# A change to a kernel

A Trainium2 kernel in Tile for eight cores. Each change is traced through the code before it is run; then its result is given, and at the end why.

## The inputs

From the reference program:

~~~python
D_MODEL = 1024
BATCH = 1
SEQ = 512
DEPTH = 1
SSD_HEADS = 16
SSD_HEAD_DIM = 64
SSD_INNER = SSD_HEADS * SSD_HEAD_DIM
SSD_GROUPS = 2
SSD_STATE = 128
SSD_CONV_DIM = SSD_INNER + 2 * SSD_GROUPS * SSD_STATE
CONV_WIDTH = 4
SSD_CHUNK = 128
ATT_HEADS = 8
ATT_KV_HEADS = 2
ATT_HEAD_DIM = 64
ATT_WIDTH = ATT_HEADS * ATT_HEAD_DIM
IDX_HEADS = 4
IDX_HEAD_DIM = 64
TOPK_MAX = 256
Q_BLOCK = 128
POOL_WINDOWS = (2, 4, 8, 16)
POOL_GROUPS = 4
POOL_GROUP_DIM = 128
POOL_WIDTH = POOL_GROUPS * POOL_GROUP_DIM
N_BRANCH = 3
FFN_HIDDEN = ((8 * D_MODEL // 3 + 255) // 256) * 256
EPS = 1e-6
IN_SIZES = (SSD_INNER, SSD_CONV_DIM, SSD_HEADS, ATT_WIDTH, ATT_KV_HEADS * ATT_HEAD_DIM, ATT_KV_HEADS * ATT_HEAD_DIM, IDX_HEADS * IDX_HEAD_DIM, IDX_HEAD_DIM, IDX_HEADS, POOL_WIDTH, N_BRANCH * D_MODEL)
kernel_name = "hybrid_ssd_dsa_pool_gated_block"
_first_inputs = setup_float32
_narrow_inputs = setup_float32
~~~

The reference program's inputs, by name, type and shape, before any split over the cores:

~~~text
x: bfloat16 [1, 512, 1024]
norm1_w: bfloat16 [1, 1024]
w_in: bfloat16 [1, 1024, 7252]
conv_w: bfloat16 [1, 4, 1536]
conv_b: bfloat16 [1, 1536]
dt_bias: bfloat16 [1, 16]
a_log: bfloat16 [1, 16]
d_skip: bfloat16 [1, 16]
ssd_norm_w: bfloat16 [1, 1024]
pool_w: bfloat16 [1, 4, 128, 128]
pool_scale: bfloat16 [1, 512]
w_up_ssd: bfloat16 [1, 1024, 1024]
w_up_attn: bfloat16 [1, 512, 1024]
w_up_pool: bfloat16 [1, 512, 1024]
w_out: bfloat16 [1, 1024, 1024]
norm2_w: bfloat16 [1, 1024]
w_ffn_in: bfloat16 [1, 1024, 5632]
w_ffn_out: bfloat16 [1, 2816, 1024]
final_norm_w: bfloat16 [1024]
~~~

## The kernel

This version passes the check below. Parts that the changes do not touch are left out, as marked.

~~~python
import concourse.bass as bass
import concourse.tile as tile
from concourse import mybir
F32 = mybir.dt.float32
BF = mybir.dt.bfloat16
ALU = mybir.AluOpType
ACTF = mybir.ActivationFunctionType
AX = mybir.AxisListType
ET = mybir.EngineType
D = 1024
T = 512
EPS = 1e-6
NEG = -1e30
Z0, X0, B0, C0, DT0, Q0, K0, V0, QI0, KI0, WI0, U0, G0 = (
    0, 1024, 2048, 2304, 2560, 2576, 3088, 3216, 3344, 3600, 3664, 3668, 4180)
FH = 2816
FS = FH // 8
MT = ((0, 128), (128, 128), (256, 96))
NB = 10
SEGO = (0, 512, 896, 1152)
def input_shard_spec():
    return {}
def kernel(tc, ins, outs):
    nc = tc.nc
    groups = [list(range(8))]
    x = ins["x"][0]
    w_in = ins["w_in"][0]
    out = outs[0][0]
    mm = nc.tensor.matmul
    vec_, act_, pool_ = nc.vector, nc.scalar, nc.gpsimd
    with (
        tc.manual_schedule(engines={ET.PE, ET.Activation, ET.DVE, ET.Pool, ET.SP}),
        tc.sbuf_pool(name="cst", bufs=1) as cst,
        tc.sbuf_pool(name="wts", bufs=1) as wts,
        tc.sbuf_pool(name="act", bufs=1) as act,
        tc.psum_pool(name="ps", bufs=6) as ps,
        tc.psum_pool(name="pt", bufs=2) as pt,
    ):
        def bank(name, dt=F32, n=512):
            return ps.tile([128, n], dt, name=name, tag="mm")
        def v8(p):
            return p[:].rearrange("p (m q) -> p m q", m=8)
        rG = act.tile([128, 8, 3, 64], BF, name="rG")
        rP = act.tile([128, 8, 64], BF, name="rP")
        rA2 = act.tile([128, 8, 64], BF, name="rA2")
        rE1 = act.tile([128, 3, 8, 64], BF, name="rE1")
        rE2 = act.tile([128, 2, 8, 64], BF, name="rE2")
        with tc.collective(replica_groups=groups, shared_outs=[rG[:], rP[:], rA2[:], rE1[:], rE2[:]], sems=6) as cc:
            sG, sP, sA2, sE1, sKV, sE2 = cc.sems
            def r128(v):
                return v.rearrange("(k p) -> k p", p=128)
            def wsl(c0, n):
                return w_in[:, bass.ds(c0, n)].rearrange("(k p) n -> p k n", p=128)
            chain = []
            def ld(o, i, after=None):
                d = nc.sync.dma_start(out=o, in_=i)
                prev = after if after is not None else (chain[-4] if len(chain) >= 4 else None)
                if prev is not None:
                    tc.add_manual_dep(d.ins, prev.ins.name, mybir.DependencyInfo(mybir.DependencyClass.Sync, mybir.DependencyReason.DATA),
                                      reason="queue depth")
                chain.append(d)
            def wld(name, c0, n, parts=2, after=None):
                t = wts.tile([128, 8, n], BF, name=name)
                src = wsl(c0, n)
                q = 8 // parts
                for i in range(parts):
                    ld(t[:, q * i:q * i + q, :], src[:, q * i:q * i + q, :], after)
                return t
            wqi = wts.tile([128, 8, 324], BF, name="wqi")
            xx = act.tile([128, 4, D], BF, name="xx")
            act_.dma_start(out=xx[:, 0, :], in_=x[0:128, :])
            w1r = cst.tile([8, 128], BF, name="w1r")
            act_.dma_start(out=w1r[:], in_=r128(ins["norm1_w"][0]))
            pid_sp = nc.sync.partition_id()
            pid_g = nc.gpsimd.partition_id()
            ug = pid_sp // 2
            x0 = act.tile([67, D], BF, name="x0")
            nc.sync.dma_start(out=x0[3:67, :], in_=x[bass.ds(pid_sp * 64, 64), :])
            nc.sync.dma_start(out=x0[0:3, :], in_=x[bass.ds((pid_sp + 7) % 8 * 64 + 61, 3), :])
            nc.sync.dma_start(out=xx[:, 1, :], in_=x[128:256, :])
            nc.sync.dma_start(out=wqi[:], in_=wsl(QI0, 324))
            for n in (2, 3):
                nc.sync.dma_start(out=xx[:, n, :], in_=x[128 * n:128 * n + 128, :])
            rows = cst.tile([26, 128], BF, name="rows")
            cw, cb = ins["conv_w"][0], ins["conv_b"]
            for j in range(4):
                nc.sync.dma_start(out=rows[4 + 4 * j:8 + 4 * j, :], in_=cw[j, 1024:1536].rearrange("(t c) -> t c", t=4))
            nc.sync.dma_start(out=rows[21:25, :], in_=cb[0, 1024:1536].rearrange("(t c) -> t c", t=4))
            nc.sync.dma_start(out=rows[0:4, :], in_=cw[:, bass.ds(pid_sp * 128, 128)])
            nc.sync.dma_start(out=rows[20:21, :], in_=cb[:, bass.ds(pid_sp * 128, 128)])
            nc.sync.dma_start(out=rows[25:26, :], in_=ins["pool_scale"][:, bass.ds(ug * 128, 128)])
            wBC = wts.tile([128, 8, 512], BF, name="wBC")
            bcs = wsl(B0, 512)
            for i in range(2):
                ld(wBC[:, 2 * i:2 * i + 2, :], bcs[:, 2 * i:2 * i + 2, :])
            h2 = cst.tile([128, 6], BF, name="h2")
            for i, nm in enumerate(("dt_bias", "a_log", "d_skip")):
                nc.sync.dma_start(out=h2[:, 2 * i:2 * i + 2], in_=ins[nm][:, bass.ds(pid_sp * 2, 2)].to_broadcast([128, 2]))
            zrow = cst.tile([128, T], BF, name="zrow")
            vec_.memset(zrow[:], 0.0)
            epsc = cst.tile([128, 1], F32, name="epsc")
            vec_.memset(epsc[:], EPS)
            oneb = cst.tile([128, 128], BF, name="oneb")
            vec_.memset(oneb[:], 1.0)
            onem = cst.tile([128, 128], BF, name="onem")
            vec_.memset(onem[:], 1.0 / D)
            def rsqrt(o, i, tmp):
                act_.activation(out=tmp, in_=i, func=ACTF.Sqrt, bias=epsc[:i.shape[0]])
                vec_.reciprocal(out=o, in_=tmp)
            def warm(n):
                p = pt.tile([128, T], F32, name="warm", tag="tr")
                for _ in range(n):
                    mm(p[:], lhsT=oneb[:], rhs=zrow[:], start=True, stop=True)
            one_f = cst.tile([128, 128], F32, name="one_f")
            pool_.memset(one_f[:], 1.0)
            idf = cst.tile([128, 128], F32, name="idf")
            pool_.affine_select(out=idf[:], in_=one_f[:], compare_op=ALU.is_equal, fill=0.0, base=0,
                                pattern=[[-1, 128]], channel_multiplier=1)
            idb = cst.tile([128, 128], BF, name="idb")
            pool_.tensor_copy(out=idb[:], in_=idf[:])
            tb = cst.tile([128, 2], F32, name="tb")
            act_.activation(out=tb[:, 0:1], in_=epsc[:], func=ACTF.Sqrt)
            ftab = cst.tile([67, 8], F32, name="ftab")
            pool_.memset(ftab[:], 1.0)
            pool_.memset(ftab[0:3, 0:1], 0.0)
            flag = cst.tile([67, 1], F32, name="flag")
            pool_.tensor_copy(out=flag[:], in_=ftab[:, bass.ds(pid_g, 1)])
            dup = cst.tile([128, 128], BF, name="dup")
            for a in range(2):
                dv = dup[64 * a:64 * a + 64, :].rearrange("k (b c l) -> k c b l", b=4, c=2)
                for b in range(2):
                    pool_.tensor_copy(out=dv[:, b], in_=idf[64 * a:64 * a + 64, 64 * a:64 * a + 64].rearrange("k (b l) -> k b l", b=4))
            qibd = act.tile([128, 2, 128], BF, name="qibd")
            pool_.memset(qibd[:], 0.0)
            which = cst.tile([1, 128], F32, name="which")
            pool_.iota(which[:].rearrange("p (b c l) -> p b c l", b=4, c=2), pattern=[[0, 4], [1, 2], [0, 16]], base=1, channel_multiplier=0,
                       allow_small_or_imprecise_dtypes=True)
            qrow = cst.tile([1, 128], F32, name="qrow")
            pool_.iota(qrow[:].rearrange("p (b c l) -> p b c l", b=4, c=2), pattern=[[16, 4], [0, 2], [1, 16]], base=0, channel_multiplier=0,
                       allow_small_or_imprecise_dtypes=True)
            qtab = cst.tile([1, 8], F32, name="qtab")
            pool_.iota(qtab[:], pattern=[[64, 8]], base=0, channel_multiplier=0, allow_small_or_imprecise_dtypes=True)
            pool_.tensor_scalar(out=qrow[:], in0=qrow[:], scalar1=qtab[:, bass.ds(pid_g, 1)], scalar2=None, op0=ALU.add)
            kpos = cst.tile([128, T], F32, name="kpos")
            pool_.iota(kpos[:], pattern=[[1, T]], base=0, channel_multiplier=0, allow_small_or_imprecise_dtypes=True)
            pows = cst.tile([128, NB], F32, name="pows")
            for i in range(NB):
                vec_.memset(pows[:, i:i + 1], 1.0625 * 3.0 ** -(i + 1))
            warm(8)
            ssq = act.tile([128, 5, 2], F32, name="ssq")
            rstd = act.tile([128, 5], F32, name="rstd")
            rms = act.tile([128, 5], F32, name="rms")
            def sq_act(src, n, c):
                jk = act.tile([128, D], BF, name="jk", tag="segd", bufs=2)
                act_.activation(out=jk[:src.shape[0], :src.shape[1]], in_=src, func=ACTF.Square, scale=1.0 / 32.0, accum_out=ssq[:src.shape[0], n, c:c + 1])
            def sq_vec(src, n, c):
                jk = act.tile([128, D], BF, name="jk", tag="segd", bufs=2)
                return vec_.scalar_tensor_tensor(out=jk[:src.shape[0], :src.shape[1]], in0=src, scalar=1.0 / D, in1=src,
                                          op0=ALU.mult, op1=ALU.mult, accum_out=ssq[:src.shape[0], n, c:c + 1])
            sq_act(x0[:, 0:512], 4, 0)
            sq_vec(x0[:, 512:], 4, 1)
            vec_.tensor_tensor(out=ssq[:67, 4, 0:1], in0=ssq[:67, 4, 0:1], in1=ssq[:67, 4, 1:2], op=ALU.add)
            act_.activation(out=rms[:67, 4:5], in_=ssq[:67, 4, 0:1], func=ACTF.Sqrt, bias=epsc[:67])
            sq_act(xx[:, 0, :], 0, 0)
            sq_act(xx[:, 1, :], 1, 0)
            xop = pt.tile([128, 8, 68], BF, name="xop", tag="tr")
            for k in range(8):
                nc.tensor.transpose(xop[:, k, 0:67], x0[:, k * 128:(k + 1) * 128], idb[:67, :67])
            vps = pt.tile([128, 64], BF, name="vps", tag="tr")
            nc.tensor.transpose(vps[:, 0:8], w1r[:, :], idb[:8, :8])
            w1 = cst.tile([128, 8], F32, name="w1")
            xoT = act.tile([128, 8, 64], BF, name="xoT")
            vec_.reciprocal(out=rstd[:67, 4:5], in_=rms[:67, 4:5])
            x0n = act.tile([67, D], BF, name="x0n", tag="L", bufs=2)
            vec_.tensor_scalar(out=x0n[:], in0=x0[:], scalar1=rstd[:67, 4:5], scalar2=flag[:], op0=ALU.mult, op1=ALU.mult)
            vec_.tensor_copy(out=w1[:], in_=vps[:, 0:8])
            vec_.tensor_copy(out=xoT[:], in_=xop[:, :, 3:67])
            warm(3)
            xwp = pt.tile([128, 8, 68], BF, name="xwp", tag="tr")
            for k in range(8):
                nc.tensor.transpose(xwp[:, k, 0:67], x0n[:, k * 128:(k + 1) * 128], idb[:67, :67])
            warm(1)
            xw = act.tile([128, 8, 68], BF, name="xw")
            for h in range(2):
                sl = slice(4 * h, 4 * h + 4)
                vec_.tensor_tensor(out=xw[:, sl, 0:67], in0=xwp[:, sl, 0:67], in1=w1[:, sl].unsqueeze(2).to_broadcast([128, 4, 67]), op=ALU.mult)
            xo = xw[:, :, 3:67]
            def rst(a):
                sl = slice(2 * a, 2 * a + 2)
                act_.activation(out=rms[:, sl], in_=ssq[:, sl, 0], func=ACTF.Sqrt, bias=epsc[:])
            def scale(a):
                sl = slice(2 * a, 2 * a + 2)
                vec_.reciprocal(out=rstd[:, sl], in_=rms[:, sl])
                for n in (2 * a, 2 * a + 1):
                    vec_.tensor_scalar(out=xx[:, n, :], in0=xx[:, n, :], scalar1=rstd[:, n:n + 1], scalar2=None, op0=ALU.mult)
            rst(0)
            sq_act(xx[:, 2, :], 2, 0)
            sq_act(xx[:, 3, :], 3, 0)
            rst(1)
            sE1t = act.tile([128, 3, 64], BF, name="sE1t")
            e1 = bank("e1")
            for a in range(2):
                for k in range(8):
                    mm(e1[64 * a:64 * a + 64, 0:64], lhsT=wqi[:, k, 256:320], rhs=xo[:, k, :], start=(k == 0), stop=(k == 7))
            e1c = vec_.tensor_copy(out=sE1t[:, 0, :], in_=e1[:, 0:64])
            cc.remote_dma_broadcast_einops(rE1[:, 0], sE1t[:, 0], remote_sem=sE1, repeat="R P F -> S P R F")
            scale(0)
            for i in (2, 3):
# ... lines 209 to 217 left out
            wi = act.tile([128, 2], F32, name="wi")
            vec_.tensor_copy(out=wi[0:64, :], in_=qip[0:64, 128:132:2])
            vec_.tensor_copy(out=wi[64:128, :], in_=qip[64:128, 129:132:2])
            wx = wld("wx", pid_sp * 128 + X0, 128)
            wkv = wts.tile([128, 8, 386], BF, name="wkv")
            ld(wkv[:, :, 256:258], wsl(pid_sp * 2 + DT0, 2))
            for h in range(2):
                ld(wkv[:, 4 * h:4 * h + 4, 258:386], wsl(ug * 128 + U0, 128)[:, 4 * h:4 * h + 4, :])
            for h in range(2):
                ld(wkv[:, 4 * h:4 * h + 4, 0:256], wsl(K0, 256)[:, 4 * h:4 * h + 4, :])
            rows2 = cst.tile([24, 128], BF, name="rows2")
            for i, nm in enumerate((ins["norm2_w"][0], ins["final_norm_w"], ins["ssd_norm_w"][0])):
                nc.sync.dma_start(out=rows2[8 * i:8 * i + 8, :], in_=r128(nm))
            wq = wts.tile([128, 8, 512], BF, name="wq", tag="wq")
            for h in range(4):
                ld(wq[:, 2 * h:2 * h + 2, :], wsl(Q0, 512)[:, 2 * h:2 * h + 2, :])
            wz = wld("wz", pid_sp * 128 + Z0, 128)
            pw = wts.tile([128, 128], BF, name="pw")
            nc.sync.dma_start(out=pw[:], in_=ins["pool_w"][0].rearrange("g c d -> (g c) d")[bass.ds(ug * 128, 128), :])
            wg = wld("wg", pid_sp * 384 + G0, 384, 4)
            wpa = wts.tile([128, 8, D], BF, name="wpa")
            for h in range(4):
# ... lines 240 to 245 left out
            def wfull(name, src):
                t = wts.tile([128, 8, D], BF, name=name)
                for q in range(8):
                    ld(t[:, q, :], src[128 * q:128 * q + 128, :])
                return t
            wus = wfull("wus", ins["w_up_ssd"][0])
            wo = wfull("wo", ins["w_out"][0])
            wfi = wts.tile([128, 8, 2, FS], BF, name="wfi")
            wfo = wts.tile([128, 3, D], BF, name="wfo", tag="wq")
            def ldfi(q, after=None):
                for ab in (1, 0):
                    ld(wfi[:, 4 * q:4 * q + 4, ab, :],
                       ins["w_ffn_in"][0][512 * q:512 * q + 512, bass.ds(pid_sp * FS + ab * FH, FS)].rearrange("(k p) n -> p k n", p=128), after)
            def ldfo(after):
                for i, (o, n) in enumerate(MT):
                    ld(wfo[:n, i, :], ins["w_ffn_out"][0][bass.ds(pid_sp * FS + o, n), :], after)
            ldfi(0)
            ldfi(1)
            xT = act.tile([128, 8, T], BF, name="xT", tag="R8")
            xtp = [ps.tile([128, 2, T], BF, name="xtp", tag="mm") for _ in range(4)]
            warm(2)
            wcp = pt.tile([128, 64], F32, name="wcp", tag="tr")
            mm(wcp[:, 0:1], lhsT=which[0:1, :], rhs=one_f[0:1, 0:1], start=True, stop=True)
            mm(wcp[:, 1:2], lhsT=qrow[0:1, :], rhs=one_f[0:1, 0:1], start=True, stop=True)
            wcol = cst.tile([128, 2], F32, name="wcol")
            act_.copy(out=wcol[:], in_=wcp[:, 0:2])
            cmask = cst.tile([128, 512], BF, name="cmask")
# ... lines 273 to 275 left out
            vps2 = pt.tile([128, 64], BF, name="vps2", tag="tr")
            nc.tensor.transpose(vps2[:, 0:26], rows[:, :], idb[:26, :26])
            vec = cst.tile([128, 26], F32, name="vec")
            act_.copy(out=vec[:], in_=vps2[:, 0:26])
            pad = act.tile([128, T + 3], BF, name="pad")
            pool_.memset(pad[:, 0:3], 0.0)
            diag = act.tile([128, 20, 128], BF, name="diag")
# ... lines 283 to 291 left out
            etp = pt.tile([128, 128], BF, name="etp", tag="tr")
            nc.tensor.transpose(etp[:], dup[:], idb[:])
            et = cst.tile([128, 128], BF, name="et")
# ... lines 295 to 299 left out
            def xev(b):
                for k in (2 * b, 2 * b + 1):
                    if b % 2:
                        act_.activation(out=xT[:, k, :], in_=xtp[b][:, k % 2, :], func=ACTF.Copy, scale=w1[:, k:k + 1])
                    else:
                        vec_.tensor_scalar(out=xT[:, k, :], in0=xtp[b][:, k % 2, :], scalar1=w1[:, k:k + 1], scalar2=None, op0=ALU.mult)
            xev(0)
            xev(1)
            xev(3)
            cc.wait_inc(sE1, 16, acquire=[rE1[:, 0]])
            kiT = rE1[:, 0].rearrange("p r f -> p (r f)")
            rs = []
            for i in range(2):
                sp = bank("sp")
                mm(sp[:], lhsT=qibd[:, i, :], rhs=kiT, start=True, stop=True)
                r = act.tile([128, T], BF, name=f"relu{i}")
                vec_.tensor_scalar(out=r[:], in0=sp[:], scalar1=0.0, scalar2=wi[:, i:i + 1], op0=ALU.max, op1=ALU.mult)
                rs.append(r)
            def proj(w, name, n=128):
                p = bank(name)
                for k in range(8):
                    mm(p[:n, :], lhsT=w(k), rhs=xT[:, k, :], start=(k == 0), stop=(k == 7))
                return p
            sE2t = act.tile([128, 8, 2, 64], BF, name="sE2t")
            def bc(t):
                p = bank("bc")
                for k in range(8):
                    mm(p[:, 0:67], lhsT=wBC[:, k, 128 * t:128 * t + 128], rhs=xw[:, k, 0:67], start=(k == 0), stop=(k == 7))
                bp = act.tile([128, 67], BF, name=f"bp{t}")
                act_.copy(out=bp[:], in_=p[:, 0:67])
                return bp
            def bconv(t, bp):
                p = bank("bcv")
                for j in range(4):
                    mm(p[:, 0:64], lhsT=diag[:, 4 + 4 * j + t, :], rhs=bp[:, j:j + 64], start=(j == 0), stop=(j == 3))
                gsl = slice(4 * (t % 2), 4 * (t % 2) + 4)
                act_.activation(out=sE2t[:, gsl, t // 2, :], in_=p[:, 0:64].unsqueeze(1).to_broadcast([128, 4, 64]), func=ACTF.Silu,
                                bias=vec[:, 21 + t:22 + t])
# ... lines 338 to 340 left out
            score = act.tile([128, T], F32, name="score")
# ... lines 342 to 346 left out
            amask = act.tile([128, T], BF, name="amask")
            def search():
                mnx = act.tile([128, 4], F32, name="mnx")
# ... lines 350 to 353 left out
                stp = act.tile([128, NB], F32, name="stp")
                off = act.tile([128, NB], F32, name="off")
                vec_.tensor_scalar(out=stp[:], in0=pows[:], scalar1=mnx[:, 2:3], scalar2=None, op0=ALU.mult)
                vec_.tensor_scalar(out=off[:], in0=stp[:], scalar1=wcol[:, 0:1], scalar2=None, op0=ALU.mult)
                lo = act.tile([128, NB + 1], F32, name="lo")
                up = act.tile([128, NB + 1], F32, name="up")
                own = act.tile([128, NB + 1], F32, name="own")
                md = act.tile([128, NB + 1], F32, name="md")
                cnt = act.tile([128, NB], F32, name="cnt")
                oth = act.tile([128, NB], F32, name="oth")
# ... lines 364 to 367 left out
                ge = act.tile([128, T], BF, name="ge")
# ... lines 369 to 386 left out
            def tick(n):
                for _ in range(2 * n):
                    next(se, None)
            tri = cst.tile([128, 512], BF, name="tri")
# ... lines 391 to 393 left out
            neg = cst.tile([128, 128], BF, name="neg")
# ... lines 395 to 398 left out
            xdt = act.tile([128, 2, 4, 128], BF, name="xdt")
            pool_.memset(xdt[:], 0.0)
            qbd = act.tile([128, 4, 128], BF, name="qbd")
            pool_.memset(qbd[:], 0.0)
            dcol = act.tile([128, 1], F32, name="dcol")
            pool_.tensor_copy(out=dcol[0:64, :], in_=h2[0:64, 4:5])
            pool_.tensor_copy(out=dcol[64:128, :], in_=h2[64:128, 5:6])
            wins = cst.tile([128, 4], F32, name="wins")
            for i in range(4):
                pool_.memset(wins[:, i:i + 1], float(2 << i))
            win = cst.tile([128, 1], F32, name="win")
            pool_.tensor_copy(out=win[:], in_=wins[:, bass.ds(pid_g // 2, 1)])
            dif = cst.tile([128, 144], F32, name="dif")
            pool_.iota(dif[:], pattern=[[1, 144]], base=0, channel_multiplier=-1, allow_small_or_imprecise_dtypes=True)
            inw = cst.tile([128, 144], F32, name="inw")
# ... lines 414 to 416 left out
            cnts = cst.tile([128, 2], F32, name="cnts")
# ... lines 418 to 420 left out
            pbd = cst.tile([128, 2, 144], BF, name="pbd")
            dcn = cst.tile([128, 128], F32, name="dcn")
# ... lines 423 to 426 left out
            ict = cst.tile([128, 17], F32, name="ict")
# ... lines 428 to 434 left out
            for t in range(2):
                cc.remote_dma_broadcast_einops(rE2[:, t], sE2t[:, :, t, :], remote_sem=sE2, rearrange="R P S F -> S P R F")
            us = act.tile([128, 4, 128], BF, name="us")
            dt = act.tile([128, 4, 2], F32, name="dt")
            vps_ = []
            def du(c):
                vp = bank("vp")
                for k in range(8):
                    mm(vp[:, 0:130], lhsT=xT[:, k, c * 128:(c + 1) * 128], rhs=wkv[:, k, 256:386], start=(k == 0), stop=False)
                mm(vp[:, 0:2], lhsT=idb[:], rhs=h2[:, 0:2], start=False, stop=True)
                vps_.append(vp)
# ... lines 446 to 448 left out
            xs = act.tile([128, T], BF, name="xs")
# ... lines 450 to 455 left out
            ea = act.tile([128, 2], F32, name="ea")
            act_.activation(out=ea[:], in_=h2[:, 2:4], func=ACTF.Exp)
            ah = act.tile([128, 4, 2], BF, name="ah")
# ... lines 459 to 462 left out
            tp = pt.tile([128, T], BF, name="tpx", tag="tr")
            for c in range(4):
                nc.tensor.transpose(tp[:, c * 128:(c + 1) * 128], xs[:, c * 128:(c + 1) * 128], idb[:])
            vps3 = pt.tile([128, 64], BF, name="vps3", tag="tr")
            nc.tensor.transpose(vps3[:, 0:24], rows2[:, :], idb[:24, :24])
            vec2 = cst.tile([128, 24], F32, name="vec2")
            act_.copy(out=vec2[:], in_=vps3[:, 0:24])
            w2h = act.tile([128, 8], F32, name="w2h")
            pool_.tensor_scalar(out=w2h[:], in0=vec2[:, 0:8], scalar1=0.5, scalar2=None, op0=ALU.mult)
            id2 = cst.tile([128, 128], BF, name="id2")
            pool_.tensor_scalar(out=id2[:], in0=idf[:], scalar1=2.0, scalar2=None, op0=ALU.mult)
            xsT = act.tile([128, T], BF, name="xsT")
# ... lines 475 to 493 left out
            for t in (1, 2):
                cc.remote_dma_broadcast_einops(rE1[:, t], sE1t[:, t], remote_sem=sKV, repeat="R P F -> S P R F")
            acp = bank("acp")
            acv = acp[:, 0:8].rearrange("p (c j) -> p c j", c=4)
# ... lines 498 to 501 left out
            nac = act.tile([128, 16], F32, name="nac")
# ... lines 503 to 505 left out
            def seg(j):
                ab = bank("ab")
                for c in range(4):
                    mm(ab[:, 128 * c:], lhsT=ah[:, c, j:j + 1].to_broadcast([128, 128]), rhs=tri[:, :T - 128 * c], start=(c == 0), stop=(c == 3))
                abs_.append(ab)
                ad = bank("ad")
                for c in range(4):
                    mm(ad[:, 128 * c:128 * c + 128], lhsT=ah[:, c, j:j + 1].to_broadcast([128, 128]), rhs=tri[:, 0:128], start=(c == 0), stop=False)
                mm(ad[:].rearrange("p (b l) -> p b l", b=4), lhsT=idb[:], rhs=neg[:].unsqueeze(1).to_broadcast([128, 4, 128]), start=False, stop=True)
                segs.append(ad[:].rearrange("p (b l) -> p b l", b=4))
            def decay(j):
                ab, segd = abs_[j], segs[j]
                L = act.tile([128, 1280], BF, name="L", tag="L", bufs=2)
                for b in range(3):
                    o, n = SEGO[b], T - 128 * b
                    act_.activation(out=L[:, o + 128:o + n], in_=ab[:, 128 * b + 128:], func=ACTF.Exp, scale=-1.0, bias=nacs[:, b, j:j + 1])
                for b in range(4):
                    o = SEGO[b]
                    act_.activation(out=L[:, o:o + 128], in_=segd[:, b, :], func=ACTF.Exp, scale=-1.0, bias=nacl[:, b, j:j + 1])
                Ls.append(L)
            tick(5)
            icr = cst.tile([128, 17], F32, name="icr")
# ... lines 528 to 535 left out
            plb = act.tile([128, T], BF, name="plb")
            act_.activation(out=plb[:, 16:], in_=pp[:, 16:], func=ACTF.Copy, scale=icr[:, 16:17])
            seg(1)
            cc.wait_inc(sE2, 32, acquire=[rE2[:]])
            BT, CT = [rE2[:, t].rearrange("p r f -> p (r f)") for t in range(2)]
            cbt = act.tile([128, 1280], BF, name="cbt")
            cbps = []
            def cb_(bs):
                p = pt.tile([128, T], F32, name="cbp", tag="tr")
                o, w = 0, []
                for b in bs:
                    n = T - 128 * b
                    mm(p[:, o:o + n], lhsT=BT[:, b * 128:(b + 1) * 128], rhs=CT[:, b * 128:], start=True, stop=True)
                    w.append((cbt[:, SEGO[b]:SEGO[b] + n], p[:, o:o + n]))
                    o += n
                for d, s in w:
                    act_.copy(out=d, in_=s)
# ... lines 553 to 555 left out
            th = act.tile([128, T], BF, name="th")
# ... lines 557 to 559 left out
            sGt = act.tile([128, 8, 3, 64], BF, name="sGt")
            def gatep(b):
                return proj(lambda k: wg[:, k, 128 * b:128 * b + 128], "gp")
            def gatee(b, p):
                act_.activation(out=sGt[:, :, b, :], in_=p[:].rearrange("p (s f) -> p s f", s=8), func=ACTF.Tanh, scale=0.5)
            tick(3)
            vec_.tensor_tensor(out=plb[:, 0:16], in0=pp[:, 0:16], in1=icr[:, 0:16], op=ALU.mult)
            sPt = act.tile([128, 8, 64], BF, name="sPt")
            mp = bank("mp")
            mm(mp[:], lhsT=pw[:], rhs=plb[:], start=True, stop=True)
            act_.activation(out=sPt[:], in_=mp[:].rearrange("p (s f) -> p s f", s=8), func=ACTF.Copy, scale=vec[:, 25:26])
            cc.remote_dma_broadcast_einops(rP[:], sPt[:], remote_sem=sP, rearrange="R P S F -> S P R F")
            gp0 = gatep(0)
            gatee(0, gp0)
            sz = act.tile([128, T], BF, name="sz")
            cc.wait_inc(sKV, 32, acquire=[rE1[:, 1:3]])
            kT = rE1[:, 1].rearrange("p r f -> p (r f)")
            att = act.tile([128, 8, T], BF, name="att", tag="xx")
# ... lines 578 to 587 left out
            for i in range(4):
                mx = act.tile([128, 4], F32, name=f"mx{i}")
# ... lines 590 to 594 left out
            vtp = pt.tile([128, T], BF, name="vtp", tag="tr")
            for c in range(4):
                nc.tensor.transpose(vtp[:, c * 128:(c + 1) * 128], rE1[:, 2, 2 * c:2 * c + 2].rearrange("p r f -> p (r f)"), idb[:])
            v2 = act.tile([128, 4, 128], BF, name="v2")
# ... lines 599 to 607 left out
            def prob(i):
                vec_.reciprocal(out=mxs[i][:, 2:3], in_=mxs[i][:, 1:2])
                pn = act.tile([128, T], BF, name=f"pn{i}", tag="pn", bufs=2)
                vec_.tensor_scalar(out=pn[:], in0=prs[i], scalar1=mxs[i][:, 2:3], scalar2=None, op0=ALU.mult)
                tp = pt.tile([128, T], BF, name="tpp", tag="tr")
                for c in range(4):
                    nc.tensor.transpose(tp[:, c * 128:(c + 1) * 128], pn[:, c * 128:(c + 1) * 128], idb[:])
                return tp[:].rearrange("p (c q) -> p c q", c=4)
            gp2 = gatep(2)
            tvs = [prob(0), prob(1)]
            y1 = act.tile([128, T], F32, name="y1")
            vec_.scalar_tensor_tensor(out=y1[:], in0=xs[:], scalar=dcol[:], in1=yp[:], op0=ALU.mult, op1=ALU.add)
            sA2t = act.tile([128, 8, 64], BF, name="sA2t")
            vec_.scalar_tensor_tensor(out=sA2t[:].rearrange("p s f -> p (s f)"), in0=y1[:], scalar=0.5, in1=sz[:], op0=ALU.mult, op1=ALU.mult)
            cc.remote_dma_broadcast_einops(rA2[:], sA2t[:], remote_sem=sA2, rearrange="R P S F -> S P R F")
            gatee(2, gp2)
            cc.remote_dma_broadcast_einops(rG[:].rearrange("p r t f -> p r (t f)"), sGt[:].rearrange("p r t f -> p r (t f)"),
                                           remote_sem=sG, rearrange="R P S F -> S P R F")
            vec_.tensor_copy(out=pT[:, :, 0, :], in_=tvs[0])
            vec_.tensor_copy(out=pT[:, :, 1, :], in_=tvs[1])
            act_.activation(out=tb[:, 1:2], in_=epsc[:], func=ACTF.Sqrt)
            cc.wait_inc(sP, 16, acquire=[rP[:]])
            u1 = bank("u1")
            for m in range(8):
                for k in range(4):
                    mm(v8(u1)[:, m, :], lhsT=wup[:, k, m * 128:(m + 1) * 128], rhs=rP[:, 2 * k, :], start=(k == 0), stop=(k == 3))
            tvs.append(prob(2))
            tvs.append(prob(3))
            cc.wait_inc(sA2, 16, acquire=[rA2[:]])
            nsq = act.tile([128, 8, 64], BF, name="nsq", tag="sq")
            act_.activation(out=nsq[:], in_=rA2[:], func=ACTF.Square)
            act_.copy(out=pT[:, :, 2, :], in_=tvs[2])
            vec_.tensor_copy(out=pT[:, :, 3, :], in_=tvs[3])
            ya = act.tile([128, 4, 64], BF, name="ya")
            def bq(r):
                return r[:].unsqueeze(1).to_broadcast([128, 8, 64])
            def bm(c0):
                return vec2[:, c0:c0 + 8].unsqueeze(2).to_broadcast([128, 8, 64])
            yw = act.tile([128, 8, 64], BF, name="yw")
            pool_.tensor_tensor(out=yw[:], in0=rA2[:], in1=bm(16), op=ALU.mult)
            nyp = bank("nyp")
            for k in range(8):
                mm(nyp[:, 0:64], lhsT=onem[:], rhs=nsq[:, k, :], start=(k == 0), stop=(k == 7))
            ry = act.tile([128, 64], F32, name="ry")
            nya = act.tile([128, 64], F32, name="nya")
            rsqrt(ry[:], nyp[:, 0:64], nya[:])
            u0s = []
            def u0m(h):
                u0 = bank("u0")
                u0v = u0[:, 0:256].rearrange("p (m q) -> p m q", m=4)
                for m in range(4):
                    for k in range(8):
                        mm(u0v[:, m, :], lhsT=wus[:, k, (4 * h + m) * 128:(4 * h + m + 1) * 128], rhs=yw[:, k, :], start=(k == 0), stop=(k == 7))
                u0s.append(u0v)
            u0m(0)
            cc.wait_inc(sG, 16, acquire=[rG[:]])
            gv = rG[:].rearrange("p r t f -> p (r t) f")
            m1 = act.tile([128, 8, 64], F32, name="m1")
            m2 = act.tile([128, 8, 64], F32, name="m2", tag="segd", bufs=2)
            m3 = act.tile([128, 8, 64], F32, name="m3")
            g0 = act.tile([128, 8, 64], F32, name="g0", tag="score")
            mg = act.tile([128, 8, 64], BF, name="mg")
            vec_.scalar_tensor_tensor(out=g0[:], in0=gv[:, 0:8], scalar=1.0, in1=bq(ry), op0=ALU.add, op1=ALU.mult)
            vec_.scalar_tensor_tensor(out=m1[:], in0=gv[:, 16:24], scalar=1.0, in1=v8(u1), op0=ALU.add, op1=ALU.mult)
            ops = [bank("op") for _ in range(2)]
            for i in range(4):
                for c in range(4):
                    mm(ops[i // 2][:, 128 * (i % 2):128 * (i % 2) + 128], lhsT=v2[:, c, :], rhs=pT[:, c, i, :], start=(c == 0), stop=(c == 3))
            for i, f in enumerate((act_.copy, vec_.tensor_copy)):
                for a in range(2):
                    f(out=ya[64 * a:64 * a + 64, 2 * i:2 * i + 2, :],
                      in_=ops[i][64 * a:64 * a + 64, 0:256].rearrange("p (i q) -> p i q", i=2)[:, :, 64 * a:64 * a + 64])
            u0m(1)
            for h in range(2):
                sl = slice(4 * h, 4 * h + 4)
                vec_.tensor_tensor(out=m3[:, sl], in0=u0s[h], in1=g0[:, sl], op=ALU.mult)
                pool_.tensor_tensor(out=m1[:, sl], in0=m1[:, sl], in1=m3[:, sl], op=ALU.add)
            hv = []
            for h in range(2):
                sl = slice(4 * h, 4 * h + 4)
                u2 = bank("u2")
                u2v = u2[:, 0:256].rearrange("p (m q) -> p m q", m=4)
                for m in range(4):
                    for k in range(4):
                        mm(u2v[:, m, :], lhsT=wua[:, k, (4 * h + m) * 128:(4 * h + m + 1) * 128], rhs=ya[:, k, :], start=(k == 0), stop=(k == 3))
                vec_.scalar_tensor_tensor(out=m2[:, sl], in0=gv[:, 8 + 4 * h:12 + 4 * h], scalar=1.0, in1=u2v, op0=ALU.add, op1=ALU.mult)
                vec_.tensor_tensor(out=mg[:, sl], in0=m1[:, sl], in1=m2[:, sl], op=ALU.add)
            for q in range(2):
                hp = bank("hp")
                hv.append(hp[:, 0:256].rearrange("p (m q) -> p m q", m=4))
                mm(hp[:, 0:256], lhsT=id2[:], rhs=xoT[:, 4 * q:4 * q + 4, :].rearrange("p m q -> p (m q)"), start=True, stop=False)
            hT = act.tile([128, 8, 64], F32, name="hT")
            hw = act.tile([128, 8, 64], BF, name="hw")
        rHt = wts.tile([128, 2, 8, 4, 64], BF, name="rHt", tag="wBC")
        rH = [rHt[:, q] for q in range(2)]
        rR = act.tile([128, 8, 64], F32, name="rR", tag="y1")
        rC = [wts.tile([128, 8, 4, 64], BF, name=f"rC{i}", tag=("wg", "wkv")[i]) for i in range(2)]
        rOb = wts.tile([128, 8, 1024], BF, name="rOb", tag="wpa")
        rO = [rOb[0:64, 4 * q:4 * q + 4].rearrange("p a (b c) -> p (a b) c", b=2) for q in range(2)]
        with tc.collective(replica_groups=groups, shared_outs=[rH[0], rH[1], rR[:], rC[0][:], rC[1][:], rO[0], rO[1]], sems=7) as cc:
            sH0, sH1, sR, sC0, sC1, sO0, sO1 = cc.sems
            for kh, q in ((0, 0), (0, 1), (1, 0), (1, 1)):
                for m in range(4):
                    for k in range(4 * kh, 4 * kh + 4):
                        mm(hv[q][:, m, :], lhsT=wo[:, k, (4 * q + m) * 128:(4 * q + m + 1) * 128], rhs=mg[:, k, :],
                           start=False, stop=(k == 7 and m == 3))
            for q in range(2):
                sl = slice(4 * q, 4 * q + 4)
                hs = vec_.tensor_tensor(out=hw[:, sl], in0=hv[q], in1=w2h[:, sl].unsqueeze(2).to_broadcast([128, 4, 64]), op=ALU.mult)
                cc.remote_dma_broadcast_einops(rH[q].rearrange("p r k f -> p r (k f)"), hw[:, sl].rearrange("p k f -> p (k f)"),
                                               remote_sem=(sH0, sH1)[q], repeat="R P F -> S P R F")
            ldfo(hs)
            n2q = act.tile([128, 8, 64], BF, name="n2q", tag="sq")
            n2p = bank("n2p")
            for q in range(2):
                sl = slice(4 * q, 4 * q + 4)
                act_.activation(out=n2q[:, sl], in_=hv[q], func=ACTF.Square, scale=0.5)
            for k in range(8):
                mm(n2p[:, 0:64], lhsT=onem[:], rhs=n2q[:, k, :], start=(k == 0), stop=(k == 7))
            r2 = act.tile([128, 64], F32, name="r2")
            n2a = act.tile([128, 64], F32, name="n2a")
            rsqrt(r2[:], n2p[:, 0:64], n2a[:])
            cc.remote_dma_broadcast_einops(rR[:], r2[:], remote_sem=sR, repeat="R P F -> S P R F")
            for q in range(2):
                sl = slice(4 * q, 4 * q + 4)
                vec_.tensor_scalar(out=hT[:, sl], in0=hv[q], scalar1=0.5, scalar2=None, op0=ALU.mult)
            warm(6)
            act_.activation(out=tb[:, 1:2], in_=epsc[:], func=ACTF.Silu)
            rRf = rR[:].rearrange("p r f -> p (r f)")
            fb = [bank("pab") for _ in range(6)]
            for q in range(2):
                cc.wait_inc((sH0, sH1)[q], 16, acquire=[rH[q]])
                for i, (o, n) in enumerate(MT):
                    for ab in (1, 0):
                        for k in range(4):
                            mm(fb[2 * i + ab][:n, :], lhsT=wfi[:, 4 * q + k, ab, o:o + n], rhs=rH[q][:, :, k, :],
                               start=(q == 0 and k == 0), stop=(q == 1 and k == 3))
            cc.wait_inc(sR, 16, acquire=[rR[:]])
            acts, bns, ans, sls = [], [], [], []
            for i, (o, n) in enumerate(MT):
                bns.append(act.tile([128, T], BF, name=f"bn{i}", tag=f"bn{i}"))
                ans.append(act.tile([128, T], F32, name="an", tag="segd", bufs=2))
                sls.append(act.tile([128, T], BF, name=f"sl{i}", tag="pn", bufs=2))
                acts.append(act.tile([128, T], BF, name=f"ac{i}", tag=f"relu{i}" if i < 2 else "ge"))
            def evb(i):
                o, n = MT[i]
                vec_.tensor_tensor(out=bns[i][:n, :], in0=fb[2 * i + 1][:n, :], in1=rRf[:n, :], op=ALU.mult)
            def eva(i):
                o, n = MT[i]
                vec_.tensor_tensor(out=ans[i][:n, :], in0=fb[2 * i][:n, :], in1=rRf[:n, :], op=ALU.mult)
                act_.activation(out=sls[i][:n, :], in_=ans[i][:n, :], func=ACTF.Silu)
            def prod(i):
                n = MT[i][1]
                vec_.tensor_tensor(out=acts[i][:n, :], in0=sls[i][:n, :], in1=bns[i][:n, :], op=ALU.mult)
            evb(0)
            eva(0)
            evb(1)
            prod(0)
            eva(1)
            evb(2)
            prod(1)
            eva(2)
            prod(2)
            sCb = act.tile([128, 2, 8, 4, 64], BF, name="sCb", tag="R8")
            for q in range(2):
                sCt = sCb[:, q]
                fo = [bank("fo") for _ in range(4)]
                for ii in ((0, 1), (2,)):
                    for m in range(4):
                        for i in ii:
                            o, n = MT[i]
                            mm(fo[m][:], lhsT=wfo[:n, i, (4 * q + m) * 128:(4 * q + m + 1) * 128], rhs=acts[i][:n, :], start=(i == 0), stop=(i == 2))
                for m in range(4):
                    pv = fo[m][:].rearrange("p (s f) -> p s f", s=8)
                    if m % 2:
                        vec_.tensor_copy(out=sCt[:, :, m, :], in_=pv)
                    else:
                        act_.copy(out=sCt[:, :, m, :], in_=pv)
                cc.remote_dma_broadcast_einops(rC[q][:].rearrange("p r k f -> p r (k f)"), sCt.rearrange("p r k f -> p r (k f)"),
                                               remote_sem=(sC0, sC1)[q], rearrange="R P S F -> S P R F")
            act_.activation(out=tb[:, 1:2], in_=epsc[:], func=ACTF.Sqrt)
            h3 = act.tile([128, 8, 64], F32, name="h3", tag="m1")
            h3w = act.tile([128, 8, 64], BF, name="h3w")
            sq3 = act.tile([128, 8, 64], BF, name="sq3", tag="sq")
            s3p = bank("s3p")
            op = pt.tile([64, D], BF, name="opt", tag="tr")
            for q in range(2):
                cc.wait_inc((sC0, sC1)[q], 16, acquire=[rC[q][:]])
                fp = bank("fp")
                for r in range(8):
                    mm(fp[:, 0:256], lhsT=idb[:], rhs=rC[q][:, r].rearrange("p k f -> p (k f)"), start=(r == 0), stop=(r == 7))
                sl8 = slice(4 * q, 4 * q + 4)
                vec_.tensor_tensor(out=h3[:, sl8, :], in0=fp[:, 0:256].rearrange("p (k f) -> p k f", k=4), in1=hT[:, sl8, :], op=ALU.add)
                act_.activation(out=sq3[:, sl8, :], in_=h3[:, sl8, :], func=ACTF.Square)
                vec_.tensor_tensor(out=h3w[:, sl8, :], in0=h3[:, sl8, :], in1=bm(8)[:, sl8, :], op=ALU.mult)
                if q == 0:
                    warm(6)
                for k in range(4 * q, 4 * q + 4):
                    mm(s3p[:64, 0:1], lhsT=sq3[:, k, :], rhs=onem[:, 0:1], start=(k == 0), stop=(k == 7))
                for m in range(4 * q, 4 * q + 4):
                    nc.tensor.transpose(op[:, m * 128:(m + 1) * 128], h3w[:, m, :], idb[:])
            r3 = act.tile([64, 2], F32, name="r3")
            rsqrt(r3[:, 1:2], s3p[:64, 0:1], r3[:, 0:1])
            sOt = act.tile([64, D], BF, name="sOt")
            act_.activation(out=sOt[:, 0:512], in_=op[:, 0:512], func=ACTF.Copy, scale=r3[:, 1:2])
            vec_.tensor_scalar(out=sOt[:, 512:], in0=op[:, 512:], scalar1=r3[:, 1:2], scalar2=None, op0=ALU.mult)
            ov = out.rearrange("(r p) (q d) -> p r q d", p=64, q=2)
            for q in range(2):
                cc.remote_dma_broadcast_einops(rO[q], sOt[:, 512 * q:512 * q + 512], remote_sem=(sO0, sO1)[q], repeat="R P F -> S P R F")
            for q in range(2):
                cc.wait_inc((sO0, sO1)[q], 16, acquire=[rO[q]])
                nc.sync.dma_start(out=ov[:, :, q, :], in_=rO[q])
~~~

## The check

Each version is built for the chip and then run in the instruction-level simulator with its race detector on. The run must end, and the outputs must be finite and agree with the reference within bounds. A version can fail by a data race, a semaphore race, a deadlock, NaN or inf, wrong values, a read of memory that it has not written, or a refusal by the build. The simulator fills memory that was never written with NaN and refuses most reads of bytes that still belong to an earlier tile. Tile gives a tile its slot at its first write; tiles of one tag take their slots in the order in which the code first writes them, while other ready work may be reordered; a deadlock over slots is found when the kernel is built.

## Change 1, to the kernel above

~~~diff
--- before.py
+++ after.py
@@ -1,5 +1,6 @@
 import concourse.bass as bass
 import concourse.tile as tile
+from concourse.libnrt import PhysicalAddress, get_dma_mask_from_physical, logical_to_physical_core_id
 from concourse import mybir
 F32 = mybir.dt.float32
 BF = mybir.dt.bfloat16
@@ -812,8 +813,16 @@
             act_.activation(out=sOt[:, 0:512], in_=op[:, 0:512], func=ACTF.Copy, scale=r3[:, 1:2])
             vec_.tensor_scalar(out=sOt[:, 512:], in0=op[:, 512:], scalar1=r3[:, 1:2], scalar2=None, op0=ALU.mult)
             ov = out.rearrange("(r p) (q d) -> p r q d", p=64, q=2)
+            for arm in tc.SwitchCoreId([mybir.EngineType.Pool], n=128):
+                rank = arm.logical % 8
+                phys = [logical_to_physical_core_id(arm.logical - rank + r, arm.node_id_4, trn_type="TRN2") for r in range(8)]
+                mask = [get_dma_mask_from_physical(ph, phys[0]) for ph in phys]
+                to = PhysicalAddress.from_phys(phys[0], node_id=arm.node_id_4)
+                for q in range(2):
+                    cc.remote_dma(rO[q][:, rank], sOt[:, 512 * q:512 * q + 512], remote_sem=(sO0, sO1)[q], pid=to.pnc,
+                                  routing_id=to.rid, dma_engine_mask=mask[rank])
+                if rank == 0:
+                    for q in range(2):
+                        cc.wait_inc((sO0, sO1)[q], sum(m.bit_count() for m in mask), acquire=[rO[q]])
             for q in range(2):
-                cc.remote_dma_broadcast_einops(rO[q], sOt[:, 512 * q:512 * q + 512], remote_sem=(sO0, sO1)[q], repeat="R P F -> S P R F")
-            for q in range(2):
-                cc.wait_inc((sO0, sO1)[q], 16, acquire=[rO[q]])
                 nc.sync.dma_start(out=ov[:, :, q, :], in_=rO[q])
~~~

### Trace

1. Hunks, in order.
 - Import hunk: adds `PhysicalAddress`, `get_dma_mask_from_physical` and `logical_to_physical_core_id`. No memory is touched.
 - Added switch: `for arm in tc.SwitchCoreId([mybir.EngineType.Pool], n=128)`, one arm per logical core, on Pool only. It touches `rank`, `phys`, `mask` and `to`.
 - Added send: `cc.remote_dma(rO[q][:, rank], sOt[:, 512 * q:512 * q + 512], ...)`, twice per arm, with semaphores `sO0` and `sO1`, destination core `phys[0]`.
 - Added wait: under `if rank == 0`, `cc.wait_inc((sO0, sO1)[q], sum(...), acquire=[rO[q]])`.
 - Removed: the two `remote_dma_broadcast_einops` calls into `rO[q]`, and the unconditional `cc.wait_inc(..., 16, acquire=[rO[q]])`.
 - Kept, outside the switch: `nc.sync.dma_start(out=ov[:, :, q, :], in_=rO[q])` for q = 0 and 1.

2. Shapes of the send. `rOb` is `[128, 8, 1024]` BF. `rO[q] = rOb[0:64, 4 * q:4 * q + 4].rearrange("p a (b c) -> p (a b) c", b=2)` is [64, 8, 512], because a = 4 and b = 2 merge to 8. Then `rO[q][:, rank]` is [64, 512] for rank 0, 3 or 7. The source `sOt[:, 512*q:512*q+512]` is [64, 512] BF. Shapes and dtypes agree. For rank 3, q = 0 the destination is a = 1, b = 1, bytes 3072 to 4095 of the partition. For rank 7, q = 1 it is a = 7, b = 1, bytes 15360 to 16383. The sixteen ranges are disjoint and fill 16384 bytes, so no two senders write the same bytes of core 0.

3. Destination core. `rank = arm.logical % 8`; `arm.logical - rank + r` enumerates the group of eight. For logical 0 it gives 0..7; for logical 13, rank is 5 and it gives 8..15; for logical 127, rank is 7 and it gives 120..127. `to` is built from `phys[0]` in every arm. All eight ranks therefore send to rank 0, and none sends to ranks 1 to 7.

4. Semaphore count on rank 0. Is the new count what arrives? The removed wait used 16 for eight broadcast senders, which is two increments per sender. Here sender r uses `dma_engine_mask=mask[rank]`, and rank 0 waits for the sum of `m.bit_count()` over the same eight masks. If each engine in a mask posts one increment, as the Trainium skill's page "DMA: Bandwidth & Descriptors" describes for participating engines, the sum is exactly the full count of all eight sends for one q. A mask of two engines each would give the old 16 again. `sO0` and `sO1` are separate, so a half q = 1 arrival cannot fill the count for q = 0. On the printed lines the count closes. What the helper returns for the self pair `(phys[0], phys[0])` is not printed.

5. Source ordering. `sOt[:, 0:512]` is written by Scalar and `sOt[:, 512:]` by Vector. Both sends read `sOt` from Pool inside the switch. `sOt` is an ordinary tile, written before the switch in the code, and the tracked read makes Pool wait for both writers. Nothing writes `sOt` afterwards. This source read is ordered.

6. Operand legality. `sOt` and `rO` are in SBUF and Pool issues the remote DMA; no PSUM operand enters. The partition range is 0 to 63, dim 0 steps one row, and each later dimension stays inside one partition. No illegal operand appears.

7. Old contents of `rOb`. It is `wts.tile([128, 8, 1024], BF, name="rOb", tag="wpa")`, so it takes the slot of `wpa`, 8 x 1024 x 2 = 16384 bytes per partition, the same size. `wpa` was loaded earlier with weights. The peers' permission to write `rOb` on core 0 is tied to the second `tc.collective` with `shared_outs` listing `rO[0]` and `rO[1]`, and that entry is unchanged. The sends also come after `sC0` and `sC1` were waited on. So rank 0's landing area is handled as before.

8. The store on rank 0. Is the SP store ordered after the arrivals? Pool waits for the sum with `acquire=[rO[q]]` in arm rank 0, and the store reads `rO[q]` after the switch. The acquire is an access of `rO[q]` on Pool, so the SP read takes a wait on Pool's arm. All eight blocks [64, 512] per q have then landed. Rank 0 stores 64 x 8 x 512 x 2 elements, which is the 512 x 1024 output. Rank 0 looks right.

9. The store on rank 1. Who writes `rO[0]` on core 1 before `nc.sync.dma_start(out=ov[:, :, 0, :], in_=rO[0])`?
 - Own send: arm 1 writes `rO[0][:, 1]` on the core named by `pid=to.pnc`, which is rank 0. It writes nothing locally.
 - Peers: by step 3 every peer's `to` is rank 0.
 - The removed broadcast `repeat="R P F -> S P R F"` was the only other writer of `rO[q]`.
 - No memset or local copy into `rOb` is printed, and the text from the tile call to the end of the kernel is complete.
 So no byte of `rOb` on core 1 is ever written under that name. The same holds for a middle rank, 4, and the last, 7.

10. Is the store perhaps skipped on ranks 1 to 7? It stands in `for q in range(2):` at the indentation of `ov = ...`, outside `for arm in` and outside `if rank == 0`. SP is not in the switch's engine list `[mybir.EngineType.Pool]`. Every core's SP executes both stores, over partitions 0 to 63, all 16384 bytes. Nothing guards them.

11. What that read meets. The bytes last held `wpa`, loaded by DMA on every core. `rOb` gets no write on cores 1 to 7, so the bytes still belong to the earlier tile. The simulator refuses a read of such bytes. Were ownership moved merely by the collective's `shared_outs`, the read would return finite weights, and cores 1 to 7 would write those as output.

12. Hang check. Ranks 1 to 7 have no wait on `sO0` or `sO1`, so missing increments hold nobody there. Rank 0's wait depends on all eight sends, each issued unconditionally in its own arm. No circular wait appears. No clear of `sO0` or `sO1` is printed beside these waits.

13. Weighing. Rank 0 is sound on the printed lines. On ranks 1 to 7 the stores read `rO[0]` and `rO[1]` with no writer at all, on every schedule, so this ranks above any doubt over masks. The first event should be the refused read in the q = 0 store on a core other than rank 0. A smaller possibility is wrong values there, or a pass if only rank 0 is examined and the read is tolerated. The forecast is a read of memory that still holds another tile's data.

Verdict before the run: it reads memory that it has not written, or goes out of bounds (chance of passing: 22 in 100).

### Result

The version read memory that it had not written, or went out of bounds.

~~~text
concourse.bass_interp.WorkerFailure: Worker process crashed during simulation: 2 (exit code 1), 3 (exit code 1), 4 (exit code 1), 5 (exit code 1), 6 (exit code 1), 7 (exit code 1)
Worker 2 raised RuntimeError: Attempt to read data for sbuf tensor rOb_1227 (id: 148) accessed memory that's potentially conflicting with
- wpa_354 (line 239, id: 57)
(The other workers' errors are in this exception's `raised`, and on stderr.)
~~~

## Trying a fix

Steps 9 to 11 found this: worker 2's refused read of `rOb_1227`, still `wpa_354`'s bytes, is the unguarded store. Workers 2 to 7 are listed; worker 1 is not. The repair must confine the store to the rank that gathers, so it moves behind rank 0's `cc.wait_inc`.

~~~diff
--- before.py
+++ after.py
@@ -825,4 +825,3 @@
                     for q in range(2):
                         cc.wait_inc((sO0, sO1)[q], sum(m.bit_count() for m in mask), acquire=[rO[q]])
-            for q in range(2):
-                nc.sync.dma_start(out=ov[:, :, q, :], in_=rO[q])
+                        pool_.dma_start(out=ov[:, :, q, :], in_=rO[q])
~~~

Only rank 0 now reads `rO[0]` and `rO[1]`, and inside its arm each store waits for that arm's announced count. The store goes through Pool, the only engine in the switch; it neither casts nor transposes. Two risks remain: the check may compare `out` on every core, where ranks 1 to 7 now write nothing, and the sum of the mask bits may differ from the increments that arrive. The first weighs most. Chance of passing: 50 in 100.

The patched version passed the check.

The run confirms that the reads on the other ranks were the fault, and that rank 0's count is met in the simulator; the patched version was not run on a chip. It cures the fault and keeps the gather. Ranks 1 to 7 now store no output, and the run does not show whether anything needs it. The store's move from SP to Pool is not proven needed. Confining the store is one repair, not the only one that the rule allows: `rO[q]` could also be written on every rank that stores it. No other printed place has this slip.

## Why change 1 failed

The rule comes from the code and the message: a core may read `rO[q]` only after someone has written it there. Before the change, the `repeat="R P F -> S P R F"` broadcast filled `rO` on every rank, and the wait for 16 with `acquire=[rO[q]]` ordered the stores after it.

Here `wait_inc` declares a count, which the join pads on the other arms. Padding lets the stores there go on but brings no data.

By the code, a chip would be harmed: cores 1 to 7 would store stale bytes as output (not run).

The trace in hindsight. Step 9 decided it, by listing the writers of `rO[0]` on core 1 and finding none; step 10 showed that the stores are unguarded.

Step 8 is false in "Pool waits for the sum" and in "takes a wait on Pool's arm": `wait_inc` executes nothing on Pool, and the SP store itself waits for the count. Step 12 is false in "Ranks 1 to 7 have no wait on `sO0` or `sO1`": their stores after the join wait for rank 0's total, which the join pads on their side.

The byte ranges and core numbers recount correctly. Step 4 left the self mask open; the patched version passed with the same sum. Step 11's `wpa` loads are partly left out; the message confirms the conflict with `wpa`.

To carry over. When a broadcast is replaced by sends to one rank, list for every other rank who still writes the landing buffer, and check that each read of it is either ordered after such a write on that rank or does not run there. A count declared in one arm does not supply data to the others.
